# A change to a kernel

A Trainium2 kernel in raw Bass. Each change is traced through the code before it is run; then its result is given, and at the end why.

## The inputs

From the reference program:

~~~python
D_MODEL = 1024
BATCH = 1
SEQ = 256
DEPTH = 2
N_MIXERS = 4
NORM_EPS = 1e-6
Q_BLOCK = 128
ROPE_THETA = 10000.0
FFN_HIDDEN = -(-(8 * D_MODEL // 3) // 256) * 256
HEAD_DIM = 64
NSA_HEADS = D_MODEL // HEAD_DIM
NSA_GROUPS = 4
NSA_CMP_STRIDE = 16
NSA_CMP_LEN = 2 * NSA_CMP_STRIDE
NSA_CMP_HIDDEN = 4 * HEAD_DIM
NSA_SEL_LEN = 64
NSA_N_SEL = 16
NSA_N_LOCAL = 2
NSA_WINDOW = 512
NSA_IN = NSA_HEADS * HEAD_DIM + 6 * NSA_GROUPS * HEAD_DIM + 3 * NSA_HEADS
MLA_HEADS = D_MODEL // 64
MLA_Q_LORA = 3 * D_MODEL // 8
MLA_KV_LORA = D_MODEL // 4
MLA_NOPE = 64
MLA_ROPE = 32
MLA_V = 64
MLA_IN = MLA_Q_LORA + MLA_KV_LORA + MLA_ROPE
RET_HEADS = D_MODEL // 256
RET_QK = 256
RET_V = 2 * RET_QK
RET_CHUNK = 128
RET_IN = 2 * RET_HEADS * RET_QK + 2 * RET_HEADS * RET_V
SSD_INNER = 2 * D_MODEL
SSD_HEADDIM = 64
SSD_HEADS = SSD_INNER // SSD_HEADDIM
SSD_GROUPS = 4
SSD_STATE = 128
SSD_CONV = 4
SSD_CHUNK = 128
SSD_CONV_CH = SSD_INNER + 2 * SSD_GROUPS * SSD_STATE
~~~

The reference program's inputs, by name, type and shape:

~~~text
x: float32 [1, 256, 1024]
c: float32 [1, 1024]
positions: int32 [1, 256]
ada_w: float32 [2, 1024, 6144]
ada_b: float32 [2, 6144]
norm_mix: float32 [2, 1024]
norm_ffn: float32 [2, 1024]
ffn_w_in: float32 [2, 1024, 5632]
ffn_w_out: float32 [2, 2816, 1024]
nsa_w_in: float32 [1, 1024, 2608]
nsa_q_norm: float32 [1, 64]
nsa_k_norm: float32 [1, 3, 64]
nsa_cmp_pe: float32 [1, 2, 32, 64]
nsa_cmp_w1: float32 [1, 2, 2048, 256]
nsa_cmp_w2: float32 [1, 2, 256, 64]
nsa_w_out: float32 [1, 1024, 1024]
mla_w_in: float32 [1, 1024, 672]
mla_q_a_norm: float32 [1, 384]
mla_kv_a_norm: float32 [1, 256]
mla_w_q_b: float32 [1, 384, 1536]
mla_w_kv_b: float32 [1, 256, 2048]
mla_q_norm: float32 [1, 96]
mla_k_norm: float32 [1, 96]
mla_w_out: float32 [1, 1024, 1024]
ret_w_in: float32 [0, 1024, 6144]
ret_gn_w: float32 [0, 2048]
ret_w_out: float32 [0, 2048, 1024]
ssd_w_in: float32 [0, 1024, 5152]
ssd_conv_w: float32 [0, 4, 3072]
ssd_conv_b: float32 [0, 3072]
ssd_dt_bias: float32 [0, 32]
ssd_a_log: float32 [0, 32]
ssd_d: float32 [0, 32]
ssd_norm: float32 [0, 2048]
ssd_w_out: float32 [0, 2048, 1024]
~~~

## The kernel

This version passes the check below. Parts that the changes do not touch are left out, as marked.

~~~python
from contextlib import ExitStack
import numpy as np
import concourse.bass as bass
from concourse import mybir
F32 = mybir.dt.float32
F32R = mybir.dt.float32r
BF16 = mybir.dt.bfloat16
I32 = mybir.dt.int32
ACT = mybir.ActivationFunctionType
ALU = mybir.AluOpType
X = mybir.AxisListType.X
P = 128
S = 256
T = S // P
D = 1024
KD = D // P
EPS = 1e-6
MASKED = -1e30
FLOOR = -1e29
TINY = 1e-30
H = 16
DH = 64
G = 4
R = H // G
STRIDE = 16
CLEN = 32
NCMP = S // STRIDE - 1
CP = 32
# ... lines 29 to 31 left out
NG = 3 * H
QL, KVL, ROT, NOPE = 384, 256, 32, 64
DQ = NOPE + ROT
QU = R * DQ
MLA_IN = QL + KVL + ROT
FH = 2816
HU = 256
# ... lines 39 to 45 left out
AQ = D // 4
EARLY = 2
POOL_SEGS = (5, 6, 7, 8, 11)
ADA_ORDER = (3, 4, 2, 5, 6, 7, 8, 9, 10, 11)
BLOCKS = D // AQ
# ... lines 51 to 71 left out
U_KVC, U_KVS, U_KVW, U_QA, U_GATE, U_CMPK, U_QB, U_CMPV = range(8)
# ... lines 73 to 81 left out
PIECES = ((0, 1), (1, 1), (2, 2), (4, 2), (6, 2))
FIRST_PIECES = ((0, 2), (2, 2), (4, 2), (6, 2))
# ... lines 84 to 86 left out
T_H0 = _batches(len(FIRST_PIECES), "st")
# ... lines 88 to 98 left out
T_P0 = _batches(2 * H, "act", "dve")
# ... lines 100 to 103 left out
LATENTS = ((3, 2), (0, 2), (2, 1))
# ... lines 105 to 108 left out
T_P1 = _batches(H, "act", "dve")
# ... lines 110 to 116 left out
def rows_by_pe(seg):
    return sum(s not in POOL_SEGS for s in range(EARLY, seg))
def chunks_by_pe(a):
    return sum(n // KD not in POOL_SEGS for n in range(EARLY * KD, a))
def stationary_number(batch):
    return count_before(TP_EMPTIED, batch, "st")
VEC_GAIN, VEC_LAT, VEC_PE, VEC_NSA, VEC_QK = 0, 32, 37, 69, 73
N_VECS = 75
def trunk(nc, x_in, c_in, positions, ada_w, ada_b, norm_mix, norm_ffn, ffn_w_in, ffn_w_out,
# ... lines 126 to 129 left out
    with ctx:
        def sb(name, shape, dt, stack=ctx):
            return stack.enter_context(nc.sbuf_tensor(name, shape, dt))
        def sem(name):
            return ctx.enter_context(nc.semaphore(name))
# ... lines 135 to 147 left out
        scratch = sb("scratch", [P, 2 * D], F32)
        tfull = sb("tfull", [P, 2, 512], F32)
# ... lines 150 to 156 stand in the diff
        group_heads = sb("group_heads", [P, 1], F32)
        cond_b = sb("cond_b", [P, KD, 32], F32)
        vec_rows = sb("vec_rows", [P, P], F32)
# ... lines 160 to 171 left out
        nmax = sb("nmax", [P, 4, 2], F32)
# ... lines 173 to 177 left out
        nsa_gains = vec_cols[:, VEC_NSA:VEC_QK]
        qk_gain_cols = vec_cols[:, VEC_QK:N_VECS]
        lin = [ctx.enter_context(nc.psum_tensor(f"lin{n}", [P, 512], F32)) for n in range(4)]
        tp = [ctx.enter_context(nc.psum_tensor(f"tp{n}", [P, 512], F32)) for n in range(2)]
        sc = [ctx.enter_context(nc.psum_tensor(f"sc{n}", [P, 512], F32)) for n in range(2)]
        score = [sc[0], sc[1], lin[2], lin[3]]
        CMP_BANKS = [lin[2], lin[3], lin[0], lin[1]]
        first_mods = ExitStack()
        with first_mods:
            ada_first = sb("ada_first", [P, BLOCKS, 2, KD, AQ], F32, first_mods)
        nsa = ExitStack()
        with nsa:
# ... lines 190 to 208 stand in the diff
        with ffn:
            hid_hi = sb("hid_hi", [P, FK * S], F32R, ffn)
            hid_lo = sb("hid_lo", [P, FK * S], F32R, ffn)
# ... lines 212 to 230 left out
        o0 = kdup_o[:, :, :].rearrange("p t n -> p (t n)").rearrange("p (t n) -> p t n", t=T)
        q_tok_flat = q_tok[:, :, :].rearrange("p t n -> p (t n)")
# ... lines 233 to 239 stand in the diff
        hi_ready = sem("hi_ready")
        lo_ready = sem("lo_ready")
        slot_used = sem("slot_used")
# ... lines 243 to 245 left out
        tp_filled = sem("tp_filled")
        tp_empty_act = sem("tp_empty_act")
# ... lines 248 to 250 left out
        st_ready = sem("st_ready")
        ada_landed = [sem(f"ada_landed{n}") for n in range(ARING)]
        first_landed = [sem(f"first_landed{n}") for n in range(2 * BLOCKS)]
# ... lines 254 to 256 left out
        first_scaled = sem("first_scaled")
# ... lines 258 to 262 left out
        ada_biased = sem("ada_biased")
# ... lines 264 to 275 left out
        vec_landed = sem("vec_landed")
        vec_turned = sem("vec_turned")
        vec_ready = sem("vec_ready")
# ... lines 279 to 292 left out
        scored = sem("scored")
        maxed = sem("maxed")
# ... lines 295 to 298 left out
        cmp_added = sem("cmp_added")
        exped = sem("exped")
# ... lines 301 to 349 left out
        def weight_slot(b):
            s = 2 * b
            slot = raw[:, b % RING, :]
            def cut(k, c):
                return slot[:, 0:k * c].rearrange("p (k c) -> p k c", k=k)
            def columns(w, k0, k, c0, c):
                return w.rearrange("(k p) n -> p k n", p=P)[:, k0:k0 + k, c0:c0 + c]
            if s < KVW0:
                return columns(nsa_w_in[0], s, 2, 1024, D), cut(2, D)
            for which, first in ((0, CMPK0), (1, CMPV0)):
                if first <= s < first + 4:
                    return columns(nsa_cmp_w1[0, which], 4 * (s - first), 8, 0, CH), cut(8, CH)
            for first, c0 in NSA_UNITS.items():
                if first <= s < first + 4:
                    return columns(nsa_w_in[0], 2 * (s - first), 4, c0, 512), cut(4, 512)
            if s < OUT0:
                return columns(nsa_w_in[0], 0, KD, QKV, NG), cut(KD, NG)
            for first, w in ((OUT0, nsa_w_out), (OUT1, mla_w_out)):
                if first <= s < first + 8:
                    u, h = divmod(s - first, 4)
                    return columns(w[0], 2 * h, 4, 512 * u, 512), cut(4, 512)
            for layer, first in ((0, DOWN0), (1, DOWN1)):
                if first <= s < first + FK:
                    return columns(ffn_w_out[layer], s - first, 2, 0, D), cut(2, D)
            if s < INB1:
                return columns(mla_w_in[0], 2 * (s - IN1), 4, QL, KVL + ROT), cut(4, KVL + ROT)
            if s < KVB1:
                return columns(mla_w_in[0], 2 * (s - INB1), 4, 0, QL), cut(4, QL)
            if s < QB1:
                return columns(mla_w_kv_b[0], 0, 2, 512 * (s - KVB1), D), cut(2, D)
            return columns(mla_w_q_b[0], 0, 3, QU * ((s - QB1) // 2), QU), cut(3, QU)
# ... lines 381 to 386 left out
        vectors = [(VEC_GAIN + (2 * layer + j) * KD, KD, 0, P, g[layer].rearrange("(k p) -> k p", p=P))
# ... lines 388 to 403 left out
        def _(sp):
            firsts = (c_in[0], norm_mix[0], ada_b[0, 0:D], ada_b[0, D:2 * D])
            for n, src in enumerate(firsts):
# ... lines 407 to 419 stand in the diff
            def load_up(layer, first, b, i):
                load(b, i)
                j = b - first
                k0 = 4 * (j % 2)
                slot = raw[:, b % RING, :].rearrange("p (k two c) -> p k two c", k=4, two=2)
                for side in range(2):
                    c0 = at(i, HU * (j // 2), 2 * HU)
                    src = up_view[layer][:, k0:k0 + 4, side, bass.ds(c0, HU)]
                    sp.dma_start(slot[:, :, side, :], src).then_inc(landed[b % RING], 16)
# ... lines 429 to 456 left out
        def _(pool):
            steps = [0]
            def link(ins):
                steps[0] += 1
                ins.then_inc(pool_step, 1)
                pool.wait_ge(pool_step, steps[0])
# ... lines 463 to 467 left out
            def issue_bias(seg):
# ... lines 469 to 476 left out
                for j in range(4):
                    c0 = s6 * D + AQ * j
                    pool.dma_start(ada_bias[32 * j:32 * j + 1, n % 2, :],
                                   ada_b[layer:layer + 1, c0:c0 + AQ]).then_inc(bias_landed[n % 2], 16)
            link(nc.gpsimd.memset(ident[:], 0.0))
            nc.gpsimd.affine_select(out=ident[:], in_=ident[:], compare_op=ALU.not_equal, fill=1.0, base=0,
                                    pattern=[[-1, P]], channel_multiplier=1).then_inc(ident_ready, 1)
            nc.gpsimd.memset(ada_bias[:], 0.0).then_inc(bias_zero, 1)
            for n in range(ROT // 2):
                f = float(np.float32(np.float64(10000.0) ** (-2.0 * n / ROT)))
                ins = nc.gpsimd.memset(inv[:, n:n + 1], f)
            ins.then_inc(inv_ready, 1)
# ... lines 489 to 500 stand in the diff
                    base=t * P - CLEN + 1, pattern=[[0, H // 2], [-STRIDE, CP]], channel_multiplier=1)
            last.then_inc(consts, 1)
            pool.wait_ge(vec_ones, 1)
            for r0, nr, c0, nc_, src in vectors:
                pool.dma_start(vec_rows[r0:r0 + nr, c0:c0 + nc_], src).then_inc(vec_landed, 16)
            with nc.allow_non_contiguous_dma(reason="vectors laid out over partitions"):
# ... lines 507 to 513 stand in the diff
                if a + ARING < NSEG * KD:
                    if a // KD not in POOL_SEGS:
# ... lines 516 to 556 left out
        def _(act):
# ... lines 558 to 560 left out
            def link(ins):
                steps[0] += 1
                ins.then_inc(act_step, 1)
                act.wait_ge(act_step, steps[0])
# ... lines 565 to 571 left out
            def high_to(n):
                while made[0] < n:
                    high(made[0])
                    made[0] += 1
# ... lines 576 to 586 left out
            def scaled_high(batch, k0, nk, scale, shift=None):
# ... lines 588 to 593 left out
                for k in range(nk):
# ... lines 595 to 598 left out
                    else:
                        ins = nc.scalar.activation(dst, src, ACT.Identity, scale=scale[:, k:k + 1],
                                                   bias=shift[:, k:k + 1])
# ... lines 602 to 609 left out
            def high_from_tp(batch, dst):
                act.wait_ge(tp_filled, batch + 1)
                nc.scalar.activation(dst, tp[batch % 2][:], ACT.Copy).then_inc(st_high, 1)
            def output_high(batch0):
                for m, (k0, nk) in enumerate(PIECES):
                    act.wait_ge(tp_filled, batch0 + m + 1)
                    nc.scalar.activation(st_hi[:, k0:k0 + nk, :].rearrange("p k s -> p (k s)"),
                                         tp[(batch0 + m) % 2][:, 0:nk * S], ACT.Copy).then_inc(st_high, 1)
            def attention(n_items, item0, tp0, prob_b, prob_tb):
                for n in range(n_items + 2):
                    if n < n_items:
# ... lines 621 to 640 stand in the diff
                    for q in range(4):
                        s = up + 4 * u + 4 + q
                        b = s // 2
                        if q == 2 and (u > 0 or i is not None):
                            batch = tp0 + u - 1
                            act.wait_ge(tp_filled, at(i, batch + 1, 2))
                            nc.scalar.activation(hid_hi[:, bass.ds(at(i, (u - 1) * 512, 1024), 512)],
                                                 tp[batch % 2][:], ACT.Copy).then_inc(st_high, 1)
# ... lines 649 to 670 left out
                                 ACT.Silu).then_inc(cond_ready, 1)
# ... lines 672 to 680 stand in the diff
                for t in range(T):
                    bank = lin[2 * (unit % 2) + t]
# ... lines 683 to 685 left out
                    ev = nc.scalar.activation(dst[:, t, c0:c0 + n], bank[:, 0:n], ACT.Copy)
                ev.then_inc(unit_empty_act, 1)
            def blocks_high(b):
                act.wait_ge(a_full, b + 1)
                nc.scalar.activation(a_hi[:].rearrange("p m c -> p (m c)"), scratch[:],
                                     ACT.Copy).then_inc(a_high, 1)
# ... lines 692 to 706 left out
            for b in range(2):
                act.wait_ge(tp_filled, T_KVC + b + 1)
                nc.scalar.activation(kv_t[:, b, :], tp[(T_KVC + b) % 2][:], ACT.Copy).then_inc(tp_empty_act, 1)
                act.wait_ge(tp_empty_act, b + 1)
                for odd in range(2):
                    src = kv_t[64 * odd:64 * odd + 64, b, :].rearrange("p (j s) -> p j s", j=2)
                    act.dma_start(z[0:64, b, odd::2, :], src).then_inc(z_done, 16)
                    act.dma_start(z[64:128, b, odd::2, 0:S - 1], src[:, :, 1:S]).then_inc(z_done, 16)
            def keys_copied(b):
# ... lines 716 to 727 stand in the diff
                nc.scalar.activation(sc_t[:, b * 256:(b + 1) * 256], tp[batch % 2][:, 0:256],
                                     ACT.Copy).then_inc(tp_empty_act, 1)
# ... lines 730 to 736 left out
            nc.scalar.activation(gates_t[:], lin[2 * (U_GATE % 2)][0:NG, 0:S], ACT.Copy).then_inc(
# ... lines 738 to 841 left out
        def _(dve):
# ... lines 843 to 845 left out
            def link(ins):
                steps[0] += 1
                ins.then_inc(dve_step, 1)
                dve.wait_ge(dve_step, steps[0])
# ... lines 850 to 853 left out
            def low_to(n):
                while made[0] < n:
                    low(made[0])
                    made[0] += 1
# ... lines 858 to 888 left out
            def scaled_low(k0, nk):
                m = counts["scaled"]
                counts["scaled"] += 1
                counts["st"] += 1
                dve.wait_ge(st_high, counts["st"])
                nc.vector.tensor_tensor(
                    st_lo[:, k0:k0 + nk, :], tfull[:, m % 2, 0:nk * S].rearrange("p (k s) -> p k s", k=nk),
                    st_hi[:, k0:k0 + nk, :].bitcast(F32), ALU.subtract).then_inc(st_ready, 1)
# ... lines 897 to 906 left out
            def ada_biases(seg):
                n = rows_by_pe(seg)
                dve.wait_ge(ada_used, chunks_by_pe((seg + 1) * KD))
                dve.wait_ge(bias_landed[n % 2], 64 * (n // 2 + 1))
                nc.vector.tensor_tensor(ada_rows[:, seg % 3, :], sc[seg % 2][:, 0:AQ], ada_bias[:, n % 2, :],
                                        ALU.add).then_inc(ada_biased, 1)
# ... lines 913 to 930 left out
            def update_x(unit, row, n, done, first_tile=None):
                for t in range(T):
# ... lines 933 to 945 left out
                    nc.vector.tensor_tensor(xs, xs, tmp, ALU.add).then_inc(resid, 1)
# ... lines 947 to 953 stand in the diff
                    if n < n_items:
                        m = counts["item"]
# ... lines 956 to 968 stand in the diff
                    if n >= 2 * R + 2 and n % R == 2:
                        finish_step(n // R - 2)
            def feed_forward(up, down, unit0, tp0, at_start=lambda: None, at_end=lambda: None):
# ... lines 972 to 1000 left out
                low_to(down + 5)
# ... lines 1002 to 1009 stand in the diff
            nc.vector.tensor_scalar(scale_bias, scale_bias, 1.0, None, ALU.add)
            dve.wait_ge(ident_ready, 1)
            link(nc.vector.tensor_reduce(group_heads[:], ident[:].rearrange("p (g r) -> p g r", r=32)[:, :, 0],
                                         X, ALU.add))
            def block_rows(j):
                dve.wait_ge(first_summed, j + 1)
                if j > 0:
                    dve.wait_ge(first_turned, j)
                nc.vector.tensor_copy(ada_rows[:, 0, :], sc[0][:, 0:AQ])
                nc.vector.tensor_copy(ada_rows[:, 1, :], sc[1][:, 0:AQ]).then_inc(first_rowed, 1)
            def block_columns(j):
                dve.wait_ge(first_turned, j + 1)
                k = slice(2 * j, 2 * j + 2)
                nc.vector.tensor_tensor(ada_cols[:, 0, k], sc[0][:, AQ:AQ + 2], shift_bias[:, k], ALU.add)
                link(nc.vector.tensor_tensor(scale_cols[:, 0, k], sc[1][:, AQ:AQ + 2], scale_bias[:, k], ALU.add))
                nc.vector.tensor_tensor(scale_cols[:, 0, k], scale_cols[:, 0, k], first_cols[:, k],
                                        ALU.mult).then_inc(first_scaled, 1)
# ... lines 1027 to 1042 stand in the diff
            def normed_keys(b, c0):
                link(nc.vector.tensor_reduce(stat[:, 0, 0:T * G], sq_keys[b].rearrange(
                    "p (n d) -> p n d", d=DH), X, ALU.add))
                reciprocal_roots(T * G, [(T * G, DH)])
                src = proj[:, :, c0:c0 + G * DH].rearrange("p t (g d) -> p t g d", g=G)
                dst = kdup_o[:, b, :].rearrange("p (t g u d) -> p t g u d", t=T, g=G, u=2)
# ... lines 1049 to 1053 left out
            def blocks(b):
# ... lines 1055 to 1058 left out
                for g in range(G):
                    zg = z[:, b, g, :].rearrange("p (c m u) -> p u m c", u=2, m=CM // 2)
                    for hm in range(2):
                        src = zg[:, 0, :, hm:hm + NCMP]
# ... lines 1063 to 1071 left out
            def scaled_copy(batch, dst, gain):
                dve.wait_ge(tp_filled, batch + 1)
                nc.vector.tensor_scalar(dst, tp[batch % 2][:], gain, None, ALU.mult).then_inc(tp_empty_dve, 1)
            def normed_queries(half_of):
                c0 = half_of * D // 2
# ... lines 1077 to 1079 left out
                src = proj[:, :, c0:c0 + D // 2].rearrange("p t (h d) -> p t h d", d=DH)
                nc.vector.tensor_tensor(src, src, stat[:, 3, 0:T * 8].rearrange(
# ... lines 1082 to 1089 stand in the diff
            normed_keys(0, 1536)
            low_to(16)
# ... lines 1092 to 1101 stand in the diff
            dve.wait_ge(unit_empty_act, U_QA + 1)
            normed_queries(0)
# ... lines 1104 to 1179 left out
            def nsa_step(k):
# ... lines 1181 to 1189 left out
                nc.vector.tensor_tensor(tmp.rearrange("p (h d) -> p h d", d=DH),
                                        lin[k % 2][:].rearrange("p (h d) -> p h d", d=DH),
                                        cf.unsqueeze(2).broadcast_to([P, T * R, DH]),
                                        ALU.mult).then_inc(pv_empty, 1)
            def nsa_add(k):
# ... lines 1195 to 1198 left out
                nc.vector.tensor_tensor(og, og, tmp.rearrange("p (t n) -> p t n", t=T),
                                        ALU.add).then_inc(o_steps, 1)
                dve.wait_ge(o_steps, k + 1)
            def between_items(n):
# ... lines 1203 to 1209 stand in the diff
                nc.vector.tensor_scalar(q1_t[0:DQ, R * u + 2:R * u + 4, :].rearrange("p h s -> p (h s)"),
                                        tp[batch % 2][0:DQ, :], qk_gain_cols[0:DQ, 0:1], None,
                                        ALU.mult).then_inc(tp_empty_dve, 1)
# ... lines 1213 to 1271 left out
            def scaled_latent(c0, w, col):
                for t in range(T):
                    src = proj1[:, t, c0:c0 + w]
# ... lines 1275 to 1291 left out
            scaled_low(*LATENTS[2])
            low_to(QB1 + 1)
# ... lines 1294 to 1300 stand in the diff
                    cs_q[:, n], factor, q_gain_row[:, first:first + hw].unsqueeze(1).broadcast_to([P, T, hw]),
                    ALU.mult)
# ... lines 1303 to 1349 left out
            def mla_step(k):
# ... lines 1351 to 1356 left out
                for t in range(T):
                    ins = nc.vector.tensor_tensor(og[:, t], ps[:, t], cf[:, t * R:(t + 1) * R].unsqueeze(
                        2).broadcast_to([P, R, DH]), ALU.mult)
                ins.then_inc(pv_empty, 1)
# ... lines 1361 to 1367 stand in the diff
            update_x(U_OUT1, 0, 0, (slot_used, OUT1 + 4))
            low_to(OUT1 + 10)
# ... lines 1370 to 1377 left out
        def _(pe):
# ... lines 1379 to 1441 left out
            def x_batch(batch0, m):
                k0, nk = (FIRST_PIECES if batch0 == T_H0 else PIECES)[m]
                if k0 in (0, KD // 2):
                    next_tokens()
                transposes(batch0 + m, [scratch[:, t * D + k * P:t * D + (k + 1) * P]
                                        for k in range(k0, k0 + nk) for t in range(T)])
            def o_batch(o):
                def batch(batch0, m):
                    k0, nk = PIECES[m]
# ... lines 1451 to 1467 left out
            def ada_chunk():
                a = next_chunk[0]
# ... lines 1470 to 1476 stand in the diff
                rows_product(seg, kt, ada_ring[:, n % ARING, :]).then_inc(ada_used, 1)
                next_chunk[0] += 1
                while next_chunk[0] // KD in POOL_SEGS:
                    next_chunk[0] += KD
            def ada_turned(seg):
                pe.wait_ge(ada_biased, rows_by_pe(seg + 1))
# ... lines 1483 to 1504 left out
            def reduce_row(seg):
                wait_acc(seg)
                acc = pool_acc[:, POOL_SEGS.index(seg) % 4, :]
                for n in range(2):
                    ins = nc.tensor.matmul(sc[n][:], ones[:], acc[:, 512 * n:512 * n + 512],
# ... lines 1510 to 1541 stand in the diff
                        nc.tensor.matmul(bank[:, lo:lo + DH], pt[:, P:2 * P], v_of(i, 0), start=True, stop=False)
                        ins = nc.tensor.matmul(bank[:, lo:lo + DH], pt[:, 2 * P:3 * P], v_of(i, 1),
                                               start=False, stop=True)
                        if r == R - 1:
                            ins.then_inc(pv_done, 1)
            def feed_forward(up, down, unit0, tp0, tp_h, at_start=lambda: None, at_end=lambda: None,
                             in_down=lambda: None):
                hid0 = stationary_number(tp0)
                wait_st = st_wait(tp_h, x_batch)
# ... lines 1551 to 1625 left out
            def block_product(j):
                if j > 0:
                    pe.wait_ge(first_scaled, j)
                for seg in (1, 0):
                    pe.wait_ge(first_landed[2 * j + seg], 16)
                    for kt in range(KD):
                        g = 32 * (kt % 4)
                        ins = nc.tensor.matmul(sc[seg][g:g + 32, 0:AQ], cond_b[:, kt, :],
                                               ada_first[:, j, seg, kt, :], start=(kt < 4), stop=(kt >= 4))
                ins.then_inc(first_summed, 1)
            def block_turned(j):
                pe.wait_ge(first_rowed, j + 1)
                for seg in (1, 0):
                    for h in range(2):
                        ins = nc.tensor.matmul(sc[seg][:, AQ + h:AQ + h + 1], ada_rows[:, seg, h * P:(h + 1) * P],
                                               group_heads[:], start=True, stop=True)
                ins.then_inc(first_turned, 1)
            def first_slot(q, unit, kts):
                s = 2 * q + unit
                pe.wait_ge(lo_ready, s + 1)
                for j in kts:
                    k = 2 * q + j
                    for t, (ah, al) in enumerate(stationary(k)):
# ... lines 1649 to 1673 stand in the diff
                unit(u, s0, KT16, CH, lambda k: [(a_hi[:, k, :], a_lo[:, k, :])], among, chunk_after)
            EACH = range(4)
            pe.wait_ge(consts, 1)
            def latent_keys(k):
                if k == 2:
                    for b in range(2):
                        c0 = 1024 + 256 * b
# ... lines 1681 to 1687 stand in the diff
                for m in range(2):
# ... lines 1689 to 1698 left out
            def compressed(b, batch, hidden_batch):
# ... lines 1700 to 1704 left out
                ins.then_inc(tp_filled, 1)
# ... lines 1706 to 1712 stand in the diff
                q, j = divmod(k, 4)
# ... lines 1714 to 1717 left out
                bank = lin[2 * (U_GATE % 2)][0:NG, 0:S]
                nc.tensor.matmul(bank, wh, st_hi[:, k, :], start=(k == 0), stop=False)
                nc.tensor.matmul(bank, wl, st_hi[:, k, :], start=False, stop=False)
# ... lines 1721 to 1727 stand in the diff
                ins = nc.tensor.transpose(tp[T_G % 2][:, t * NG:(t + 1) * NG], gates_t[:, t * P:(t + 1) * P],
                                          ident[0:NG, 0:NG])
            ins.then_inc(tp_filled, 1)
# ... lines 1731 to 1760 left out
            def compressed_values(n):
                if n == 2:
# ... lines 1763 to 1765 left out
                    for j in range(8):
# ... lines 1767 to 1769 left out
                        ins = nc.tensor.matmul(CMP_BANKS[j // 2][:, u * 256:(u + 1) * 256],
                                               probc_t[:, t, (j % 4) * P:(j % 4 + 1) * P],
                                               v_cmp[:].rearrange("p g d -> p (g d)"), start=True, stop=True)
# ... lines 1773 to 1794 stand in the diff
            unit(U_OUT0, OUT0, FOUR, 512, stationary, st_wait(T_O0, o_batch(o0)))
# ... lines 1796 to 1808 left out
            def latent_transposes(m):
                k0, nk = LATENTS[m]
# ... lines 1811 to 1881 left out
~~~

## The check

Each version is built for the chip and then run in the instruction-level simulator with its race detector on. The run must end, and the outputs must be finite and agree with the reference within bounds. A version can fail by a data race, a semaphore race, a deadlock, NaN or inf, wrong values, a read of memory that it has not written, or a refusal by the build. The simulator fills memory that was never written with NaN and refuses most reads of bytes that still belong to an earlier tile.

## Change 1, to the kernel above

~~~diff
--- before.py
+++ after.py
@@ -150,7 +150,7 @@
         ident = sb("ident", [P, P], F32)
         ident_b = sb("ident_b", [P, P], BF16)
         ones = sb("ones", [P, P], F32)
-        tri = sb("tri", [P, P], BF16)
+        tri = sb("tri", [P, 2 * P], BF16)
         cmp_mask = sb("cmp_mask", [P, T, H // 2 * CP], BF16)
         first_rows = sb("first_rows", [4 * KD, P], F32)
         first_cols = sb("first_cols", [P, 3 * KD], F32)
@@ -190,19 +190,17 @@
             proj = sb("proj", [P, T, QKV], F32, nsa)
             kdup_o = sb("kdup_o", [P, 2, T * G * 2 * DH], F32, nsa)
             q_t = sb("q_t", [P, H // 2, S], F32, nsa)
-            k_even = sb("k_even", [P, 2, G, S], F32, nsa)
+            k_pair = sb("k_pair", [P, 2, G, S], F32, nsa)
             z = sb("z", [P, 2, G, S], F32, nsa)
             a_lo = sb("a_lo", [P, CM, G * CP], F32R, nsa)
-            k_odd = sb("k_odd", [P, 2, G, S], F32, nsa)
+            prob_t = sb("prob_t", [P, 3, 3 * P], F32, nsa)
             kc_t = sb("kc_t", [P, 2, G, CP], F32, nsa)
             gates = sb("gates", [P, T, NG], F32, nsa)
             gates_t = sb("gates_t", [NG, S], F32, nsa)
             v_cmp = sb("v_cmp", [P, G, DH], F32, nsa)
             cstat = sb("cstat", [P, 3, H], F32, nsa)
-            k_t = [k_even, k_odd]
         z_flat = z[:].rearrange("p b g s -> p (b g s)")
         prob = z_flat[:, 0:9 * P].rearrange("p (b n) -> p b n", b=3)
-        prob_t = z_flat[:, 9 * P:15 * P].rearrange("p (b n) -> p b n", b=2)
         probc_t = scratch[:, 0:2 * 512].rearrange("p (b n) -> p b n", b=2)
         sc_t = z_flat[:, 3 * 512:4 * 512]
         ffn = ExitStack()
@@ -233,7 +231,7 @@
         k_tok_flat = k_tok[:, :, :, :].rearrange("p t h d -> p (t h d)")
         o1 = q_tok_flat[:, 0:T * D].rearrange("p (t n) -> p t n", t=T)
         prob1 = k_tok_flat[:, 0:9 * P].rearrange("p (b n) -> p b n", b=3)
-        prob1_t = k_tok_flat[:, 9 * P:15 * P].rearrange("p (b n) -> p b n", b=2)
+        prob1_t = k_tok_flat[:, 9 * P:18 * P].rearrange("p (b n) -> p b n", b=3)
         small_in = sem("small_in")
         x_in_done = sem("x_in_done")
         landed = [sem(f"landed{n}") for n in range(RING)]
@@ -407,13 +405,22 @@
                 sp.dma_start(first_rows[n * KD:(n + 1) * KD, :],
                              src.rearrange("(k p) -> k p", p=P)).then_inc(cond_landed, 16)
             sp.dma_start(x[:], x_in[0].rearrange("(t p) n -> p t n", p=P)).then_inc(x_in_done, 16)
-            for j in range(BLOCKS):
+            def first_block(j):
                 for seg in (1, 0):
                     c0 = seg * D + AQ * j
                     sp.dma_start(ada_first[:, j, seg], ada_w[0].rearrange("(k p) n -> p k n", p=P)[
                         :, :, c0:c0 + AQ]).then_inc(first_landed[2 * j + seg], 16)
-                src, dst = weight_slot(j)
-                sp.dma_start(dst, src).then_inc(landed[j], 16)
+            def first_weights(b):
+                src, dst = weight_slot(b)
+                sp.dma_start(dst, src).then_inc(landed[b], 16)
+            first_block(0)
+            first_block(1)
+            first_weights(0)
+            first_block(2)
+            first_weights(1)
+            first_block(3)
+            first_weights(2)
+            first_weights(3)
             def load(b, i=None):
                 if b >= RING or i is not None:
                     sp.wait_ge(lo_ready, at(i, 2 * (b - RING) + 2, 8))
@@ -489,12 +496,11 @@
             nc.gpsimd.memset(ones[:], 1.0)
             nc.gpsimd.memset(ident_b[:], 0.0)
             nc.gpsimd.memset(tri[:], 0.0)
-            nc.gpsimd.memset(v_cmp[:], 0.0)
             link(nc.gpsimd.memset(cmp_mask[:], 0.0))
             nc.gpsimd.affine_select(out=ident_b[:], in_=ident_b[:], compare_op=ALU.not_equal, fill=1.0, base=0,
                                     pattern=[[-1, P]], channel_multiplier=1)
-            nc.gpsimd.affine_select(out=tri[:], in_=tri[:], compare_op=ALU.is_ge, fill=MASKED,
-                                    base=0, pattern=[[-1, P]], channel_multiplier=1)
+            nc.gpsimd.affine_select(out=tri[:, P:2 * P], in_=tri[:, P:2 * P], compare_op=ALU.is_ge,
+                                    fill=-MASKED, base=0, pattern=[[-1, P]], channel_multiplier=1)
             for t in range(T):
                 last = nc.gpsimd.affine_select(
                     out=cmp_mask[:, t, :], in_=cmp_mask[:, t, :], compare_op=ALU.is_ge, fill=MASKED,
@@ -507,7 +513,7 @@
                 for dst, src in smalls:
                     pool.dma_start(dst, src).then_inc(small_in, 16)
             pool.wait_ge(bias_zero, 1)
-            pool.wait_ge(first_landed[2 * BLOCKS - 4], 16)
+            pool.wait_ge(landed[2], 16)
             for a in range(EARLY * KD, EARLY * KD + ARING):
                 issue(a)
             def issue_next(a):
@@ -621,20 +627,18 @@
                         m = item0 + n
                         step, r = divmod(n, R)
                         act.wait_ge(maxed, m + 1)
-                        if n >= 3:
-                            act.wait_ge(tp_filled, tp0 + n - 2)
                         for t in range(T):
                             w = (t + 1) * P
                             c0 = t * P
                             e = nc.scalar.activation(
-                                prob_b[:, n % 3, c0:c0 + w], score[n % 4][:, c0:c0 + w], ACT.Exp,
-                                bias=nmax[:, n % 4, t:t + 1],
+                                prob_b[:, n % 3, c0:c0 + w], prob_b[:, n % 3, c0:c0 + w], ACT.Exp,
+                                bias=nmax[:, n % 4, t:t + 1], scale=-1.0,
                                 accum_out=sums[:, step % 4, t * R + r:t * R + r + 1])
                         e.then_inc(exped, 1)
                     if n >= 2 and TP_EMPTIED[tp0 + n - 2] == "act":
                         b = tp0 + n - 2
                         act.wait_ge(tp_filled, b + 1)
-                        nc.scalar.activation(prob_tb[:, (n - 2) % 2, 0:3 * P], tp[b % 2][:, 0:3 * P],
+                        nc.scalar.activation(prob_tb[:, (n - 2) % 3, 0:3 * P], tp[b % 2][:, 0:3 * P],
                                              ACT.Copy).then_inc(tp_empty_act, 1)
             def feed_forward(up, down, unit0, tp0):
                 def unit(u, i=None):
@@ -672,9 +676,9 @@
             squares_of_x(0, 0)
             squares_of_x(0, 1)
             for m, (k0, nk) in enumerate(FIRST_PIECES):
-                high_to(2 * m + 2)
                 act.wait_ge(first_scaled, m + 1)
                 scaled_high(T_H0 + m, k0, nk, scale_cols[:, 0, k0:k0 + nk], ada_cols[:, 0, k0:k0 + nk])
+                high_to(2 * m + 2)
             def empty_unit(unit, s_end, dst, c0, n, sq=None, ahead=4):
                 high_to(s_end + ahead)
                 unit_done(s_end)
@@ -716,12 +720,9 @@
                 for m in range(2):
                     batch = T_K + 2 * b + m
                     act.wait_ge(tp_filled, batch + 1)
-                    for u in range(2):
-                        half_p = slice(64 * u, 64 * u + 64)
-                        ev = nc.scalar.activation(
-                            k_t[u][half_p, b, 2 * m:2 * m + 2, :].rearrange("p g s -> p (g s)"),
-                            tp[batch % 2][half_p, :], ACT.Copy, scale=nsa_gains[half_p, 2 + b:3 + b])
-                    ev.then_inc(tp_empty_act, 1)
+                    nc.scalar.activation(
+                        k_pair[:, b, 2 * m:2 * m + 2, :].rearrange("p g s -> p (g s)"),
+                        tp[batch % 2][:], ACT.Copy, scale=nsa_gains[:, 2 + b:3 + b]).then_inc(tp_empty_act, 1)
             def hidden_copied(b):
                 batch = (T_SCK, T_SCV)[b]
                 act.wait_ge(tp_filled, batch + 1)
@@ -947,7 +948,7 @@
             def group_norm(src, n_cols, groups, width, squares_buf):
                 link(nc.vector.tensor_tensor(squares_buf, src, src, ALU.mult))
                 return nc.vector.tensor_reduce(stat[:, 0, n_cols:n_cols + groups], squares_buf, X, ALU.add)
-            def attention(n_items, tp0, prob_tb, emit_step, finish_step=lambda k: None,
+            def attention(n_items, item0, tp0, prob_b, prob_tb, emit_step, finish_step=lambda k: None,
                           before=lambda n: None):
                 for n in range(n_items + R + 3):
                     before(n)
@@ -956,13 +957,19 @@
                         counts["item"] += 1
                         dve.wait_ge(scored, m + 1)
                         bank = score[n % 4]
-                        nc.vector.tensor_reduce(nmax[:, n % 4, 0:1], bank[:, 0:P], X, ALU.max, negate=True)
-                        nc.vector.tensor_reduce(nmax[:, n % 4, 1:2], bank[:, P:3 * P], X, ALU.max,
-                                                negate=True).then_inc(maxed, 1)
+                        if n >= 3:
+                            dve.wait_ge(tp_filled, tp0 + n - 2)
+                        for t in range(T):
+                            w = (t + 1) * P
+                            ins = nc.vector.tensor_tensor_reduce(
+                                prob_b[:, n % 3, t * P:t * P + w], bank[:, t * P:t * P + w],
+                                tri[:, 2 * P - w:2 * P], 1.0, -MASKED, ALU.add, ALU.min,
+                                nmax[:, n % 4, t:t + 1])
+                        ins.then_inc(maxed, 1)
                     if 2 <= n < n_items + 2 and TP_EMPTIED[tp0 + n - 2] == "dve":
                         b = tp0 + n - 2
                         dve.wait_ge(tp_filled, b + 1)
-                        nc.vector.tensor_copy(prob_tb[:, (n - 2) % 2, 0:3 * P],
+                        nc.vector.tensor_copy(prob_tb[:, (n - 2) % 3, 0:3 * P],
                                               tp[b % 2][:, 0:3 * P]).then_inc(tp_empty_dve, 1)
                     if n >= 2 * R and n % R == 0:
                         emit_step(n // R - 2)
@@ -1002,8 +1009,6 @@
                 counts["st"] = st0 + FU - 1
                 low_from_tp(tp0 + FU - 1, hid_hi[:, (FU - 1) * 512:FU * 512], hid_lo[:, (FU - 1) * 512:FU * 512])
             nc.vector.memset(vec_rows[:], 1.0).then_inc(vec_ones, 1)
-            nc.vector.memset(kc_t[64:128, 0], 0.0)
-            nc.vector.memset(kc_t[0:64, 1], 0.0)
             dve.wait_ge(cond_ready, 1)
             link(nc.vector.tensor_copy(first_cols[:], lin[2][:, KD:4 * KD]))
             shift_bias, scale_bias = first_cols[:, KD:2 * KD], first_cols[:, 2 * KD:3 * KD]
@@ -1027,16 +1032,21 @@
             normalise_x()
             block_rows(0)
             block_columns(0)
-            for m, (k0, nk) in enumerate(FIRST_PIECES):
-                low_to(2 * m + 1)
-                scaled_low(k0, nk)
-                low_to(2 * m + 2)
-                if m + 1 < BLOCKS:
-                    block_rows(m + 1)
-                    block_columns(m + 1)
+            block_rows(1)
+            scaled_low(*FIRST_PIECES[0])
+            block_columns(1)
+            low_to(2)
+            scaled_low(*FIRST_PIECES[1])
+            for j in (2, 3):
+                block_rows(j)
+                low_to(2 * j)
+                block_columns(j)
+                scaled_low(*FIRST_PIECES[j])
+            low_to(10)
             dve.wait_ge(vec_turned, 1)
             nc.vector.tensor_copy(vec_cols[:], sc[0][:, AQ + 2:AQ + 2 + N_VECS]).then_inc(vec_ready, 1)
             dve.wait_ge(vec_ready, 1)
+            nc.vector.tensor_scalar(nsa_gains[:, 2:4], nsa_gains[:, 2:4], -1.0, None, ALU.mult)
             nc.vector.tensor_scalar(nsa_gains[:, 0:1], nsa_gains[:, 0:1], float(DH ** -0.5), None,
                                     ALU.mult).then_inc(scale_in_gain, 1)
             dve.wait_ge(scale_in_gain, 1)
@@ -1082,8 +1092,9 @@
                     "p (t h) -> p t h", t=T).unsqueeze(3).broadcast_to([P, T, 8, DH]),
                     ALU.mult).then_inc(xn_ready, 1)
             dve.wait_ge(first_summed, BLOCKS)
-            nc.vector.memset(k_even[64:128], 0.0)
-            nc.vector.memset(k_odd[0:64], 0.0)
+            nc.vector.memset(kc_t[64:128, 0], 0.0)
+            nc.vector.memset(kc_t[0:64, 1], 0.0)
+            nc.vector.memset(v_cmp[:], 0.0)
             link(nc.vector.memset(scratch[:], 0.0))
             low_to(12)
             dve.wait_ge(unit_empty_act, 2)
@@ -1092,10 +1103,10 @@
             blocks(0)
             dve.wait_ge(unit_empty_act, 3)
             normed_keys(1, 2048)
-            ada_biases(2)
             low_to(CMPK0)
             blocks_low()
             low_to(QB0)
+            ada_biases(2)
             low_to(QB0 + 2)
             blocks(1)
             low_to(QB0 + 4)
@@ -1203,7 +1214,7 @@
                 compressed_output(n)
                 if n % R == 1 and R <= n < 5 * R:
                     low_to(OUT0 + n // R)
-            attention(2 * H, T_P0, prob_t, nsa_step, nsa_add, between_items)
+            attention(2 * H, 0, T_P0, prob, prob_t, nsa_step, nsa_add, between_items)
             def odd_heads(u):
                 batch = T_Q1 + 2 * u + 1
                 dve.wait_ge(tp_filled, batch + 1)
@@ -1294,7 +1305,7 @@
             sin, cos = cs[:, 0], cs[:, 1]
             hw = ROT // 2
             dve.wait_ge(trig_done, 1)
-            link(nc.vector.tensor_scalar(qk_gain_cols[:, 0:1], qk_gain_cols[:, 0:1], float(DQ ** -0.5), None,
+            link(nc.vector.tensor_scalar(qk_gain_cols[:, 0:1], qk_gain_cols[:, 0:1], -float(DQ ** -0.5), None,
                                          ALU.mult))
             for n, (factor, first) in enumerate(((cos, 0), (sin, hw), (sin, 0), (cos, hw))):
                 ins = nc.vector.tensor_tensor(
@@ -1361,7 +1372,7 @@
             def output_weights(n):
                 if n % R == 1 and n < H:
                     low_to(OUT1 + n // R + 1)
-            attention(H, T_P1, prob1_t, mla_step, before=output_weights)
+            attention(H, 2 * H, T_P1, prob1, prob1_t, mla_step, before=output_weights)
             output_low(T_O1)
             low_to(OUT1 + 8)
             modulation(3, 10)
@@ -1470,7 +1481,10 @@
                 seg, kt = divmod(a, KD)
                 n = a - EARLY * KD
                 if kt == 0:
-                    pe.wait_ge(ada_biased, rows_by_pe(seg - 1))
+                    if seg == EARLY:
+                        pe.wait_ge(vec_ready, 1)
+                    else:
+                        pe.wait_ge(ada_biased, rows_by_pe(seg - 1))
                     if seg == 9:
                         pe.wait_ge(ada_out, ada_at(8))
                 pe.wait_ge(ada_landed[n % ARING], 16 * (n // ARING + 1))
@@ -1510,32 +1524,34 @@
                                            start=True, stop=True)
                 ins.then_inc(ada_red, 1)
             def attention(n_items, item0, tp0, step0, q_of, k_of, v_of, prob_b, prob_tb,
-                          before=lambda n: None):
-                for n in range(n_items + 3):
+                          before=lambda n: None, abreast=1):
+                def scores(n0):
+                    items = range(n0, n0 + abreast)
+                    if n0 + abreast > 4:
+                        pe.wait_ge(exped, item0 + n0 + abreast - 4)
+                    for t in range(T):
+                        w = (t + 1) * P
+                        for n in items:
+                            ins = nc.tensor.matmul(score[n % 4][:, t * P:t * P + w], q_of(n, t),
+                                                   k_of(n, t + 1), start=True, stop=True)
+                            if t == T - 1:
+                                ins.then_inc(scored, 1)
+                for n in range(n_items + 4):
                     before(n)
-                    if n < n_items:
-                        if n >= 4:
-                            pe.wait_ge(exped, item0 + n - 3)
-                        bank = score[n % 4]
-                        for t in range(T):
-                            w = (t + 1) * P
-                            nc.tensor.matmul(bank[:, t * P:t * P + w], q_of(n, t), k_of(n, t + 1),
-                                             start=True, stop=False)
-                            ins = nc.tensor.matmul(bank[:, 2 * t * P:(2 * t + 1) * P], ident_b[:], tri[:],
-                                                   start=False, stop=True)
-                        ins.then_inc(scored, 1)
+                    if n < n_items and n % abreast == 0:
+                        scores(n)
                     if 2 <= n < n_items + 2:
                         i = n - 2
                         pe.wait_ge(exped, item0 + i + 1)
                         transposes(tp0 + i, [prob_b[:, i % 3, j * P:(j + 1) * P] for j in range(3)])
-                    if n >= 3:
-                        i = n - 3
+                    if n >= 4:
+                        i = n - 4
                         step, r = divmod(i, R)
                         pe.wait_ge(*emptied(tp0 + i))
                         if r == 0 and step >= 2:
                             pe.wait_ge(pv_empty, step0 + step - 1)
                         bank = lin[step % 2]
-                        pt = prob_tb[:, i % 2, :]
+                        pt = prob_tb[:, i % 3, :]
                         nc.tensor.matmul(bank[:, r * DH:(r + 1) * DH], pt[:, 0:P], v_of(i, 0),
                                          start=True, stop=True)
                         lo = (R + r) * DH
@@ -1649,25 +1665,28 @@
                         ins = three(lin[2 * unit + t][:], ah, al, w_hi[:, s % RING, 512 * j:512 * j + 512],
                                     w_lo[:, s % RING, 512 * j:512 * j + 512], k == 0, k == KD - 1)
                 return ins
+            def first_pair(q, between=lambda: None):
+                pe.wait_ge(st_ready, stationary_number(T_H0) + q + 1)
+                if q + 2 < BLOCKS:
+                    x_batch(T_H0, q + 2)
+                first_slot(q, 0, (0, 1)).then_inc(slot_used, 1)
+                between()
+                first_slot(q, 1, (0, 1)).then_inc(slot_used, 1)
             block_product(0)
             x_batch(T_H0, 0)
             x_batch(T_H0, 1)
             block_turned(0)
-            for q in range(BLOCKS):
-                pe.wait_ge(st_ready, stationary_number(T_H0) + q + 1)
-                if q + 2 < BLOCKS:
-                    x_batch(T_H0, q + 2)
-                first_slot(q, 0, (0, 1)).then_inc(slot_used, 1)
-                if q + 1 < BLOCKS:
-                    block_product(q + 1)
-                    first_slot(q, 1, (0,))
-                    block_turned(q + 1)
-                else:
-                    pe.wait_ge(first_scaled, BLOCKS)
-                    pe.wait_ge(vec_landed, 16 * len(vectors))
-                    nc.tensor.transpose(sc[0][:, AQ + 2:AQ + 2 + P], vec_rows[:], ident[:]).then_inc(vec_turned, 1)
-                    first_slot(q, 1, (0,))
-                first_slot(q, 1, (1,)).then_inc(slot_used, 1)
+            block_product(1)
+            block_turned(1)
+            first_pair(0)
+            block_product(2)
+            first_pair(1, lambda: block_turned(2))
+            block_product(3)
+            first_pair(2, lambda: block_turned(3))
+            first_pair(3)
+            pe.wait_ge(first_scaled, BLOCKS)
+            pe.wait_ge(vec_landed, 16 * len(vectors))
+            nc.tensor.transpose(sc[0][:, AQ + 2:AQ + 2 + P], vec_rows[:], ident[:]).then_inc(vec_turned, 1)
             KT16 = [[0, 1, 2, 3], [4, 5, 6, 7], [8, 9, 10, 11], [12, 13, 14, 15]]
             def compress(b, u, s0, among=None, chunk_after=()):
                 pe.wait_ge(a_ready, b + 1)
@@ -1681,7 +1700,6 @@
                         transposes(T_KVC + b, [proj[:, t, c0 + P * j:c0 + P * (j + 1)]
                                                for j in range(2) for t in range(T)])
             unit(U_KVW, KVW0, FOUR, 512, stationary, latent_keys, EACH)
-            ada_chunk()
             ada_chunk()
             def transposed_keys(b):
                 next_tokens()
@@ -1706,7 +1724,6 @@
             transposed_keys(0)
             unit(U_QA, QA0, FOUR, 512, stationary, None, EACH)
             ada_chunk()
-            ada_chunk()
             transposed_keys(1)
             wait_unit(U_GATE)
             for k in range(KD):
@@ -1721,7 +1738,9 @@
                 ins = nc.tensor.matmul(bank, wh, st_lo[:, k, :], start=False, stop=(k == KD - 1))
                 if j == 3:
                     ins.then_inc(slot_used, 1)
+            ada_chunk()
             compress(0, U_CMPK, CMPK0, None, EACH)
+            ada_chunk()
             wait_tp(T_G)
             pe.wait_ge(unit_empty_act, U_GATE + 1)
             for t in range(T):
@@ -1773,22 +1792,24 @@
                         if u == 1:
                             ins.then_inc(cmp_pv, 1)
                 if n in (2, 3):
-                    pe.wait_ge(cmp_added, n - 1 if n == 2 else 4)
+                    pe.wait_ge(cmp_added, 2 if n == 2 else 4)
             def item_head(n):
                 step, r = divmod(n, R)
                 g, b = divmod(step, 2)
                 return g, b, R * g + r
             def nsa_q(n, t):
                 g, b, h = item_head(n)
-                return q_t[:, h // 2, t * P:(t + 1) * P]
+                u = 64 * (h % 2)
+                return q_t[u:u + 64, h // 2, t * P:(t + 1) * P]
             def nsa_k(n, tiles):
                 g, b, h = item_head(n)
-                return k_t[h % 2][:, b, g, 0:tiles * P]
+                u = 64 * (h % 2)
+                return k_pair[u:u + 64, b, g, 0:tiles * P]
             def nsa_v(n, t):
                 g, b, h = item_head(n)
                 c0 = 1792 + 512 * b + g * DH
                 return proj[:, t, c0:c0 + DH]
-            attention(2 * H, 0, T_P0, 0, nsa_q, nsa_k, nsa_v, prob, prob_t, compressed_values)
+            attention(2 * H, 0, T_P0, 0, nsa_q, nsa_k, nsa_v, prob, prob_t, compressed_values, 2)
             pe.wait_ge(o_steps, 8)
             for m in range(2):
                 o_batch(o0)(T_O0, m)
~~~

### Trace

1. Hunks in order.
   - `tri` becomes [P, 2P] bf16.
   - `k_even`/`k_odd` become one `k_pair`; `prob_t` becomes its own tile with three slots.
   - `prob1_t` has three slots, columns 9P:18P of `k_tok_flat`.
   - SP reorders the first loads.
   - Pool drops the `v_cmp` memset, fills the second half of `tri` with `-MASKED`, and waits on `landed[2]`.
   - ACT exponentiates `prob_b` in place with `scale=-1.0`, loses a `tp_filled` wait, and moves `high_to`.
   - `keys_copied` is one copy of all rows.
   - DVE attention uses `tensor_tensor_reduce`; memsets move; the first phase is reordered; two gains change sign.
   - PE moves and guards ada chunks, scores two items abreast with K=64, and delays PV by one iteration.
   - The `cmp_added` wait at n=2 rises from 1 to 2.

2. Space. `k_odd` frees 2·4·256·4 = 8192 bytes per partition. `prob_t` takes 3·384·4 = 4608 and `tri` grows by 256. The sum of these three shrinks. `prob1_t` ends at column 2304; the allocation of `k_tok` is left out, so its bound cannot be checked in print. A [T, H, DQ] tile would hold 3072.

3. Is the sign algebra right? `nsa_gains[:, 2:4]` is multiplied by -1, and `keys_copied` scales by column 2+b, so the bank holds -s. Adding `tri` gives -s or -s+1e30. The reduction is `ALU.min` from 1e30, so `nmax` = -max(s). ACT computes exp(-(-s) + nmax) = exp(s - max), and 0 where masked. For t=0, w=128 and `tri[:, 128:256]` is the triangle; for t=1, w=256 gives zeros then the triangle. In MLA the sign rides on the `qk_gain_cols` column that already carried DQ^-0.5 for all DQ rows. The algebra closes.

4. Operands of the new DVE instruction: one PSUM input (the bank), one SBUF bf16 input, an fp32 SBUF output. The Trainium skill's PSUM page allows at most one PSUM tensor input on VectorE, which holds here. All operands start at partition 0.

5. Who orders `tri` for DVE? PE executes `pe.wait_ge(consts, 1)` before the attention matmuls that raise `scored`, and DVE waits on `scored`. The negated gains are written before `scale_in_gain`, which DVE awaits before `normed_keys`. ACT's read follows `tp_filled` for the transposes of those keys, hence follows the write.

6. Rows of `k_pair`. The `kdup_o` layout "t g u d" with u=2 fills both 64-row halves, and the copy writes all 128 rows. `nsa_q` and `nsa_k` take the same half, 64*(h%2). h%2 equals n%2 because R=4, so banks `sc[0]`, `lin[2]` always get rows 0-63 and `sc[1]`, `lin[3]` rows 64-127. The tiling rule forbids different row tiles of one tiling mode in one bank × quadrant at once; adjacent K=64 score matmuls go to different banks, and each bank keeps one row tile. This closes.

7. Score banks. Pair n0=0 and n0=2 take no `exped` wait; n0=4 waits 2 (items 0, 1); n0=30 waits 28 (items up to 27), and items 30, 31 reuse banks of 26, 27. `exped` follows `maxed`, which follows DVE's bank read. Both halves use `start=True` and no accumulation crosses them. `nmax[n%4]` is rewritten only after `scored` of item n, which implies `exped` of item n-4.

8. `prob_b[n%3]`. DVE waits `tp_filled >= tp0+n-2`, meaning item n-3 was transposed. For n=3 that is tp0+1, item 0. ACT's removed wait is now carried through `maxed`. PE transposes item n-3 at iteration n-1, needing the `exped` of n-3 and the copy of item n-5 out of the same `tp` bank, both from earlier iterations, so no cycle arises.

9. `prob_tb`. Item i lands in slot i%3 and PV reads it at PE iteration i+4. The copy of item i+3 waits for its transpose at iteration i+5, issued after that PV. Per the skill's TensorE page MATMULs start and complete in program order, so the slot is free. The last PV is n=35, i=31, within range(36). Step s starts PV at iteration 4s+4 and waits for `pv_empty` of s-2, which DVE emits at n=4s. No cycle.

10. The compressed phase. PE at n=2 fills `lin[2]`, `lin[3]`, `lin[0]`, `lin[1]` in turn, then waits `cmp_added` 2, because scores(2) now writes both `lin[2]` and `lin[3]`. That is the needed count if one increment is given per bank in order. Does DVE give two before it waits for `scored` 3? `compressed_output(n)` is called there, but its body is left out. If it gave only one at n=2, PE and DVE would lock. `cmp_pv` is raised four times at n=2 and n=3 still waits 4; nothing printed shows a split of one. This stays the main open point.

11. First phase.
   - PE: product 0, turned 0, product 1 (`first_scaled` 1), turned 1 (`first_rowed` 2).
   - DVE: rows 0, columns 0, rows 1, `scaled_low` 0, columns 1, `low_to(2)`. `scaled_low` 0 needs ACT's `scaled_high` 0, which needs only `first_scaled` 1 and batch 0.
   - Pair 0 needs `lo_ready` 2, given before `scaled_low` 1.
   - Product 2 waits `first_scaled` 2. Pair 1 needs `lo_ready` 3 and 4, from `low_to(4)` after rows 2; DVE's columns 2 then waits turned 2, which sits between the two slots. Pair 2 repeats this with 6.
   - Pair 3 needs slots 6 and 7 from `low_to(10)`. Slots 8 and 9 would need at most `slot_used` 6 with a ring of 4, reached after pair 2. ACT's `high_to(s_end + ahead)` makes them.
   - No cycle.

12. `sc[0]` hazard. The vector transpose now comes after pair 3, and the first ada chunk writes `sc[0]`. The new `pe.wait_ge(vec_ready, 1)` at `seg == EARLY` orders it behind DVE's read.

13. Ada chunks. KVW gives 4, plus 1, QA 4 (9), plus 1, after the gate 1 (11), CMPK 4 (15), plus 1 (16). `ada_biases(2)` needs 8 chunks, reached in QA, whose slots are covered by `low_to(CMPK0)`. The preceding `low_to(QB0)` needs only the gate's slots with a ring of at least 4. Segment 4 starts at chunk 17 and waits for that bias. It closes.

14. Moved memsets. `kc_t` and `v_cmp` are cleared by DVE after `first_summed` reaches 4 and before the linked `scratch` memset. Their later fills depend on `a_ready`, raised after it. `x_batch` 3 precedes product 3 on PE, so clearing `scratch` follows its last transpose. `prob_t` overlaps `ada_first`'s tail, but its first write is far past that count.

15. Pool's `landed[2]` wait of 16: the next load into that slot waits on `lo_ready`, which follows the first landing. No other increment can meet it.

16. Every printed ordering closes. The riskiest access is the paired score write into `lin[2]` and `lin[3]`, closed by `pe.wait_ge(cmp_added, 2 if n == 2 else 4)`. The remaining risk is a deadlock there if the unseen DVE body splits its increments. The forecast is that the version passes.

Verdict before the run: it passes the check (chance of passing: 77 in 100).

### Result

The version passed the check. It also gave the right result on a Trainium2 chip.

## Why change 1 passed

A near version failed with a data race:

~~~text
PsumBankConflict: PSUM bank conflict (core 0): DVE READ(sc0) and the earlier PE WRITE(sc0) both use PSUM bank 6, partitions 0-31, and nothing orders them: the earlier instruction is PE instruction #207 and engine DVE is only synchronized with PE instructions through #194.
Prior Instruction I-3756 :  PE Matmult wait:S[ada_landed0]>=16 out=[dt.float32@sc0_set:[[512, 32], [1, 256]]] in=[dt.float32@ada_ring_set:[[3072, 128], [1, 256]], dt.float32@cond_b_set:[[256, 128], [1, 32]]] start_tensor_calc=True stop_tensor_calc=False tile_size=(128, 32) tile_position=(0, 0) 
[cut]
~~~

From that version to this one:

~~~diff
--- before.py
+++ after.py
@@ -1047,4 +1047,5 @@
             nc.vector.tensor_copy(vec_cols[:], sc[0][:, AQ + 2:AQ + 2 + N_VECS]).then_inc(vec_ready, 1)
             dve.wait_ge(vec_ready, 1)
+            nc.vector.tensor_scalar(nsa_gains[:, 2:4], nsa_gains[:, 2:4], -1.0, None, ALU.mult)
             nc.vector.tensor_scalar(nsa_gains[:, 0:1], nsa_gains[:, 0:1], float(DH ** -0.5), None,
                                     ALU.mult).then_inc(scale_in_gain, 1)
@@ -1481,5 +1482,8 @@
                 n = a - EARLY * KD
                 if kt == 0:
-                    pe.wait_ge(ada_biased, rows_by_pe(seg - 1))
+                    if seg == EARLY:
+                        pe.wait_ge(vec_ready, 1)
+                    else:
+                        pe.wait_ge(ada_biased, rows_by_pe(seg - 1))
                     if seg == 9:
                         pe.wait_ge(ada_out, ada_at(8))
~~~

The place most easily broken is `sc[0]`. The vector transpose writes it, DVE copies it into `vec_cols` and raises `vec_ready`, and the first ada chunk (seg 2, `sc[seg % 2]`) writes it again. The guard is `pe.wait_ge(vec_ready, 1)` at `seg == EARLY`.

In the near version that wait was `ada_biased` against `rows_by_pe(1)`. Its range(2, 1) is empty, so the wait was for 0 and held nothing. The message shows this: a DVE READ of sc0 against PE instruction #207, which waits on ada_landed0, on bank 6, partitions 0-31, with DVE synchronized only through #194 (likely the transpose behind `vec_turned`).

Before change 1 the same empty wait stood. Protection was indirect: DVE had made only 8 low slots before its copy, and the first later unit needs a ninth. The new `low_to(10)` runs before the copy and gives that slot early. The body of `unit` is left out, so this last link is likely.

The rule is on the Trainium skill's PSUM page, and the message enforces it: two engines on one bank × quadrant must be ordered.

The near diff's other line, the negated gains, does not touch `sc[0]`; without it the scores would have the wrong sign (not run).

The trace in hindsight. Step 12 decided it: it named the `sc[0]` hazard and the `vec_ready` line that closes it, though not that `low_to(10)` had removed the older protection. Step 16 ranked the `cmp_added` wait as riskier. Recounts agree: `exped` 28 at n0=30, 36 iterations with i=31 last, 16 chunks in step 13, 2304 columns for `prob1_t`. The run settles the doubts in steps 2, 10 and 11: the `k_tok` bound, whether `compressed_output` gives two increments, and the supply of slots 8 and 9. Steps 10, 11, 13 and 14 rested partly on left-out bodies or ring sizes.

To carry over. When a change lets one engine prepare work further ahead of a PSUM read, check whether that read was ordered only through the later supply. Evaluate the next writer's explicit wait at its first trip, since a threshold of 0 orders nothing.
